# A change to a kernel

A Trainium2 kernel in raw Bass. Each change is traced through the code before it is run; then its result is given, and at the end why.

## The inputs

From the reference program:

~~~python
D_MODEL = 1024
BATCH = 1
SEQ = 128
DEPTH = 1
DEC_BATCH = 1
DEC_SEQ = 512
PAST_LEN = 128
GRID_W = 64
MIX_W = D_MODEL
LRU_W = MIX_W // 2
LRU_BLOCKS = 8
LRU_BS = LRU_W // LRU_BLOCKS
LRU_CONV = 4
LRU_PAD_L = 2
LRU_PAD_R = 1
RGLRU_C = 8.0
GLA_W = MIX_W - LRU_W
GLA_HEADS = 4
GLA_DV = GLA_W // GLA_HEADS
GLA_DK = GLA_DV // 2
GLA_QK = GLA_HEADS * GLA_DK
GLA_RANK = 16
GLA_TAU = 16.0
GLA_CHUNK = 64
N_GROUPS = 4
EXP_PER_GROUP = 4
N_EXPERTS = N_GROUPS * EXP_PER_GROUP
TOP_K_IN_GROUP = 2
D_EXPERT = 256
EPS = 1e-6
IN_SIZES = (LRU_W, LRU_W, GLA_QK, GLA_QK, GLA_W, GLA_W, 2 * GLA_RANK)
IN_SPLITS = tuple(int(s) for s in np.cumsum(IN_SIZES)[:-1])
IN_COLS = int(sum(IN_SIZES))
kernel_name = "hybrid_lru_gla_hmoe_diffusion_step"
~~~

The reference program's inputs, by name, type and shape:

~~~text
x_prompt: float32 [1, 128, 1024]
x_sample: float32 [1, 512, 1024]
state_lru: float32 [1, 1, 2, 512]
state_gla: float32 [1, 1, 2, 4, 64, 128]
c: float32 [1, 1024]
c_ctx: float32 [1024]
ada_w: float32 [1, 1024, 6144]
ada_b: float32 [1, 6144]
norm1_g: float32 [1, 1024]
w_in: float32 [1, 1024, 2592]
conv_w: float32 [1, 4, 512]
conv_b: float32 [1, 512]
lru_wr: float32 [1, 2, 8, 64, 64]
lru_br: float32 [1, 2, 512]
lru_wi: float32 [1, 2, 8, 64, 64]
lru_bi: float32 [1, 2, 512]
lru_lam: float32 [1, 2, 512]
gla_wg: float32 [1, 2, 16, 256]
gla_bg: float32 [1, 2, 256]
gla_norm_g: float32 [1, 128]
w_out: float32 [1, 1024, 1024]
norm2_g: float32 [1, 1024]
router_gw: float32 [1, 1024, 4]
router_gb: float32 [1, 4]
router_ew: float32 [1, 1024, 16]
router_eb: float32 [1, 16]
exp_w13: float32 [1, 16, 1024, 512]
exp_w2: float32 [1, 16, 256, 1024]
final_g: float32 [1024]
~~~

## The kernel

This version passes the check below. Parts that the changes do not touch are left out, as marked.

~~~python
from contextlib import ExitStack
import concourse.bass as bass
from concourse import mybir
F32 = mybir.dt.float32
I32 = mybir.dt.int32
U32 = mybir.dt.uint32
ALU = mybir.AluOpType
ACT = mybir.ActivationFunctionType
AX = mybir.AxisListType
P = 128
EPS = 1e-6
GRID_W = 64
CHUNK = 64
RGLRU_C = 8.0
GLA_TAU = 16.0
def hybrid_step(nc, x_prompt, x_sample, state_lru, state_gla, c, c_ctx, ada_w, ada_b, norm1_g, w_in,
# ... lines 17 to 19 left out
    D = x_sample.shape[2]
    NS = x_sample.shape[1]
    NP = x_prompt.shape[1]
    N = NS + NP
    KD = D // P
    NT = N // P
    ST = NS // P
    LW = lru_br.shape[2]
    LC = LW // P
    LB = lru_wr.shape[3]
    HEADS, DK, DV = state_gla.shape[3:]
    QK = HEADS * DK
# ... lines 32 to 34 left out
    SC = NS // CHUNK
    NG = router_gw.shape[2]
    NE = router_ew.shape[2]
    EG = NE // NG
    DE = exp_w2.shape[2]
    DC = DE // P
    NOV = 2 * N // P - 1
    NU = NE + NOV
    PAD = GRID_W + 3
    PADS = NS // GRID_W * PAD
    XLP = PADS + NP + 3
# ... lines 46 to 52 left out
    with ctx:
        def sb(name, shape, dt=F32):
            return ctx.enter_context(nc.sbuf_tensor(name, shape, dt))
        def sem(name):
            return ctx.enter_context(nc.semaphore(name))
        W_WORDS = KD * 512
        wring = sb("wring", [P, 3, W_WORDS])
        xres = sb("xres", [P, NT, D])
        mixT = sb("mixT", [P, KD, N])
# ... lines 62 to 64 left out
        gd = sb("gd", [P, N])
        TMPW = 12 * N + LC * XLP + LC * N + XLP + 16 * P
        tmp = sb("tmp", [P, TMPW])
# ... lines 68 to 91 left out
        S = tmp[:, o0:o0 + 4 * NST * DV].rearrange("p (g c v) -> p g c v", g=4, c=NST)
# ... lines 93 to 100 left out
        rows = [[tmp[:, 0:D], tmp[:, D:2 * D], tmp[:, 4 * N:4 * N + D], tmp[:, 4 * N + D:4 * N + 2 * D]],
                [tmp[:, 10 * N:10 * N + D], tmp[:, 10 * N + D:10 * N + 2 * D], qk[:, 0:D], qk[:, D:2 * D]]]
        o0 = 14 * N
        h2 = tmp[:, o0:o0 + 2 * D].rearrange("p (b d) -> p b d", b=2)
        h2T = tmp[:, o0 + 2 * D:o0 + 4 * D].rearrange("p (b k n) -> p b k n", b=2, k=KD)
        mtmp = tmp[:, o0 + 4 * D:o0 + 5 * D]
# ... lines 107 to 112 left out
        gx = mix_flat[:, DC * D:DC * D + 2 * D].rearrange("p (b d) -> p b d", b=2)
# ... lines 114 to 117 left out
        aT = gd[:, 0:2 * DE].rearrange("p (b k n) -> p b k n", b=2, k=DC)
# ... lines 119 to 130 left out
        A2 = sb("A2", [P, 8, KD])
# ... lines 132 to 135 left out
        eps = sb("eps", [P, 1])
        zero = sb("zero", [P, P])
        ident = sb("ident", [P, P])
        ones = sb("ones", [P, P])
        before = sb("before", [P, P])
# ... lines 141 to 146 left out
        lfin_t = sb("lfin_t", [8, P])
        dec = sb("dec", [P, 4, NC])
# ... lines 149 to 169 stand in the diff
        tokid = sb("tokid", [P, NT])
        thresholds = sb("thresholds", [P, NT - 1])
        cnt = sb("cnt", [P, 6, NE])
        eidf = sb("eidf", [P, NOV + 1])
        eidi = sb("eidi", [P, NOV + 1], I32)
        slot_tok = sb("slot_tok", [P, NU], I32)
        slot_gate = sb("slot_gate", [P, NU])
        yidx = sb("yidx", [P, 2 * NT], I32)
# ... lines 178 to 180 left out
        ms = ctx.enter_context(nc.psum_tensor("ms", [P, 2, 512], F32))
        order = []
# ... lines 183 to 194 left out
        order += [(f"g{g}", "A") for g in range(4)] + [("k1", "A"), ("q0", "A")]
        order += gates_order(2) + gates_order(3) + [("q1", "A")] + adaln(6, 7)
        order += [("v0", "A")] + turned(6, 7) + [("v1", "A")] + adaln(8, 9)
        order += [("v2", "A")] + turned(8, 9) + [("v3", "A")] + adaln(10, 11) + [("v4", "A")] + turned(10, 11)
        for g in range(4):
            order += [(f"kT{g}", "A"), (f"at{g}0", "D"), (f"at{g}1", "D"), (f"og{g}", "A"), (f"kvA{g}", "D"), (f"kvB{g}", "D")]
        for t in range(4):
# ... lines 202 to 210 stand in the diff
        def product(name):
            return ps[:, place[name] % RING, :]
        wi = w_in[0].rearrange("(k p) n -> p k n", p=P)
        aw = ada_w[0].rearrange("(k p) n -> p k n", p=P)
        wo = w_out[0].rearrange("(k p) n -> p k n", p=P)
# ... lines 216 to 225 left out
        def weights(name):
            return wring[:, slot_of[name], :].rearrange("p (k n) -> p k n", k=KD)
# ... lines 228 to 234 left out
        consts = sem("consts")
# ... lines 236 to 241 left out
        product_ready = sem("product_ready")
        took = {"A": sem("act_took"), "D": sem("dve_took")}
        sums = sem("sums")
        roots = sem("roots")
        act_chain = sem("act_chain")
        dve_chain = sem("dve_chain")
# ... lines 248 to 264 left out
        rd_ready = sem("rd_ready")
        sg_in = sem("sg_in")
        att_ready = sem("att_ready")
        oroot = sem("oroot")
        rowsT = sem("rowsT")
# ... lines 270 to 275 stand in the diff
        lfin_ready = sem("lfin_ready")
        lfinT = sem("lfinT")
        lfin_t_out = sem("lfin_t_out")
        outs = sem("outs")
        logits_ready = sem("logits_ready")
        gexp = sem("gexp")
        gready = sem("gready")
        eexp = sem("eexp")
# ... lines 284 to 291 stand in the diff
        gx_in = [sem(f"gx_in{i}") for i in range(2)]
        x_turned = sem("x_turned")
        x_taken = sem("x_taken")
        hid = sem("hid")
        silu = sem("silu")
        act_ready = sem("act_ready")
        a_turned = sem("a_turned")
        a_taken = sem("a_taken")
        y_done = sem("y_done")
# ... lines 301 to 307 stand in the diff
        pair_sum = sem("pair_sum")
        ready_out = sem("ready_out")
# ... lines 310 to 312 left out
        at, off = [], 0
# ... lines 314 to 329 left out
        def wait_taken(eng, name):
            who, n = count(name)
            eng.wait_ge(took[who], n)
        def small_part(n):
            src, rows_n = sm_parts[n]
            if len(src.shape) == 2:
                src = src.rearrange("a (b n) -> (a b) n", n=P if rows_n > 1 else src.shape[-1])
# ... lines 337 to 469 left out
        def _(pool):
            n_chain = [0]
            def link(ins):
                n_chain[0] += 1
                ins.then_inc(pool_chain, 1)
                pool.wait_ge(pool_chain, n_chain[0])
# ... lines 476 to 515 left out
            def gather(u):
                b = u % 2
                if u >= 2:
                    pool.wait_ge(x_turned, u - 1)
# ... lines 520 to 533 stand in the diff
                        pool.wait_ge(ov["tok"], i + 1)
                        pool.sem_inc(ov_turns, 1)
                        pool.indirect_dma_start(gx[:, 0, :], None, h2_d[:, :],
                                                bass.IndirectOffsetOnAxis(ap=ov_tok[:, 0:1].bitcast(U32), axis=0)) \
                            .then_inc(ov["gx"], 16)
                        pool.wait_ge(ov["out"], (i + 1) * 16)
# ... lines 540 to 549 left out
        def _(act):
            A = nc.scalar.activation
            n_chain = [0]
            def chain(ins):
                n_chain[0] += 1
                ins.then_inc(act_chain, 1)
            def settle():
                act.wait_ge(act_chain, n_chain[0])
            def ready(name):
                act.wait_ge(product_ready, place[name] + 1)
                return product(name)
# ... lines 561 to 695 left out
            def take_yl(ch):
# ... lines 697 to 699 left out
                A(gd[:, :], ready(f"yl{ch}")[:, 0:N], ACT.Gelu_apprx_tanh).then_inc(took["A"], 1)
            wait_taken(act, "kvB3")
            for t in range(NT):
                src = ready(f"o{t}")
                for h in range(HEADS):
                    col = (h % 2) * 512 + (h // 2) * DV
                    chain(A(osq[:, h * DV:(h + 1) * DV], src[:, col:col + DV], ACT.Square, accum_out=orms[:, 0, t, h:h + 1]))
                settle()
# ... lines 708 to 729 stand in the diff
                    act.wait_ge(act_ready, u - 1)
                A(sact[:, u % 2, :], ms[:, u % 2, 0:DE], ACT.Silu).then_inc(silu, 1)
# ... lines 732 to 746 left out
            act.sem_inc(moe_done, 1)
            with act.If(n_over > 0):
                with act.Fori(0, NOV) as i:
                    with act.If(n_over > i):
                        act.wait_ge(ov["hid"], i + 1)
                        A(sact[:, 0, :], ms[:, 0, 0:DE], ACT.Silu).then_inc(ov["silu"], 1)
                        act.wait_ge(ov["y"], i + 1)
                        A(ysb[:, 0, :], ps[:, 2, :], ACT.Copy).then_inc(ov["yt"], 1)
                        act.wait_ge(ov["out"], (i + 1) * 16)
# ... lines 756 to 764 stand in the diff
            mm = nc.tensor.matmul
            def start(name):
                n = place[name]
                if n >= RING:
                    wait_taken(pe, order[n - RING][0])
                return product(name)
# ... lines 771 to 774 left out
            pe.wait_ge(consts, 1)
# ... lines 776 to 866 left out
            for g in range(4):
# ... lines 868 to 890 left out
                for name, chunks in ((f"kvA{g}", range(SC)), (f"kvB{g}", range(SC, NC))):
                    dst = start(name)
                    for cn in chunks:
                        half = slice((cn % 2) * CHUNK, (cn % 2 + 1) * CHUNK)
                        col = (cn % 2) * 512 + (cn - chunks[0]) // 2 * DV
# ... lines 896 to 906 left out
            def attend(t):
                dst = start(f"o{t}")
                cols = slice(t * P, (t + 1) * P)
                for h in range(HEADS):
                    tt, hh = h // 2, h % 2
# ... lines 912 to 926 left out
            def turn_o(t):
                dst = start(f"oT{t}")
                wait_taken(pe, f"o{t}")
                for h in range(HEADS):
                    i = nc.tensor.transpose(dst[:, h * P:(h + 1) * P], otok[:, t % 2, h * DV:(h + 1) * DV], ident[:, :])
                i.then_inc(product_ready, 1)
            for t in range(4):
                attend(t)
                wait_tile(pe, "yl", t)
                project(f"yl{t}", weights("yl"), t * P)
                if t:
# ... lines 938 to 991 stand in the diff
                if u:
                    pe.wait_ge(x_taken, u)
                for k in range(KD):
                    i = nc.tensor.transpose(ps[:, 0, k * P:(k + 1) * P], gx[:, b, k * P:(k + 1) * P], ident[:, :])
# ... lines 996 to 1013 left out
            def output(u):
# ... lines 1015 to 1017 left out
                for half in range(2):
                    if u:
                        pe.wait_ge(y_taken, 2 * u - 1 + half)
                    for k in range(DC):
# ... lines 1022 to 1028 stand in the diff
            hidden(1)
            for u in range(NE):
# ... lines 1031 to 1034 left out
                if u + 2 < NE:
                    hidden(u + 2)
# ... lines 1037 to 1042 stand in the diff
                        for k in range(KD):
                            m = nc.tensor.transpose(ps[:, 0, k * P:(k + 1) * P], gx[:, 0, k * P:(k + 1) * P], ident[:, :])
                        m.then_inc(ov["xT"], 1)
                        pe.wait_ge(ov["w"], (i + 1) * 32)
                        pe.wait_ge(ov["xg"], i + 1)
                        for k in range(KD):
                            m = mm(ms[:, 0, :], xgT[:, 0, k, :], e13[0][:, k, :], start=(k == 0), stop=(k == KD - 1))
                        m.then_inc(ov["hid"], 1)
                        pe.wait_ge(ov["act"], i + 1)
# ... lines 1052 to 1063 left out
            for n, t in enumerate(PE_SUMS):
                pe.wait_ge(yg_in[t], 32)
                for half in range(2):
                    cols = slice(half * 512, (half + 1) * 512)
# ... lines 1068 to 1071 left out
        def _(dve):
            V = nc.vector
            tt_, ts_, stt = V.tensor_tensor, V.tensor_scalar, V.scalar_tensor_tensor
            n_chain = [0]
            def chain(ins):
                n_chain[0] += 1
                ins.then_inc(dve_chain, 1)
            def settle():
                dve.wait_ge(dve_chain, n_chain[0])
            def link(ins):
                chain(ins)
                settle()
            def ready(name):
                dve.wait_ge(product_ready, place[name] + 1)
                return product(name)
# ... lines 1087 to 1111 left out
                V.tensor_reduce(mod[:, 4 * j:4 * j + 4, :], src, AX.X, ALU.add).then_inc(took["D"], 1)
# ... lines 1113 to 1279 left out
            def normed_o(t):
# ... lines 1281 to 1285 left out
                src = ready(f"o{t}").rearrange("p (b n) -> p b n", b=2)[:, :, 0:2 * DV].rearrange("p b (t n) -> p t b n", t=2)
                tt_(otok[:, t % 2, :].rearrange("p (t b n) -> p t b n", t=2, b=2), src, r, ALU.mult).then_inc(took["D"], 1)
            def gated_o(t):
                m = mixT[:, LC:, t * P:(t + 1) * P]
                stt(m, ready(f"oT{t}")[:, 0:512].rearrange("p (h n) -> p h n", h=HEADS), smT[:, GN:GN + 1], m,
                    ALU.mult, ALU.mult).then_inc(took["D"], 1)
            def gate_lru(ch):
                wait_taken(dve, f"yl{ch}")
                tt_(mixT[:, ch, :], mixT[:, ch, :], gd[:, :], ALU.mult).then_inc(yl_gated, 1)
            for t in range(NT):
                normed_o(t)
                if t < 4:
# ... lines 1298 to 1361 stand in the diff
                link(V.tensor_reduce(dst.rearrange("p (i t) -> p i t", i=2), oh_scr[:, :, :, :], AX.X, ALU.add))
            def across(row):
                return row.rearrange("p (a b e) -> p a b e", a=1, b=1).to_broadcast([P, 2, NT, NE])
            def full_units(dst, src, op, n, scr):
                m = NT - 1
# ... lines 1367 to 1412 stand in the diff
                    dve.wait_ge(hid, u - 1)
                V.tensor_copy(xgT[:, u % 2, :, :].rearrange("p k n -> p (k n)"), ps[:, 0, :]).then_inc(x_taken, 1)
            def activate(u):
                b = u % 2
                dve.wait_ge(silu, u + 1)
                if u >= 2:
                    dve.wait_ge(a_turned, u - 1)
                stt(act_sb[:, b, :], sact[:, b, :], slot_gate[:, u:u + 1], ms[:, b, DE:2 * DE], ALU.mult, ALU.mult).then_inc(act_ready, 1)
            def take_a(u):
                b = u % 2
                dve.wait_ge(a_turned, u + 1)
                if u >= 2:
                    dve.wait_ge(y_done, 2 * (u - 1))
# ... lines 1426 to 1431 stand in the diff
                take_a(u)
                if u + 2 < NE:
                    take_x(u + 2)
                    activate(u + 2)
# ... lines 1436 to 1441 stand in the diff
                        V.tensor_copy(ov_tok[:, :], slot_tok[:, bass.ds(i + NE, 1)]).then_inc(ov["tok"], 1)
                        dve.wait_ge(ov["tok"], i + 1)
                        dve.wait_ge(ov["xT"], i + 1)
                        V.tensor_copy(xgT[:, 0, :, :].rearrange("p k n -> p (k n)"), ps[:, 0, :]).then_inc(ov["xg"], 1)
                        dve.wait_ge(ov["silu"], i + 1)
                        stt(act_sb[:, 0, :], sact[:, 0, :], ov_gate[:, :], ms[:, 0, DE:2 * DE], ALU.mult, ALU.mult).then_inc(ov["act"], 1)
                        dve.wait_ge(ov["aT"], i + 1)
                        V.tensor_copy(aT[:, 0, :, :].rearrange("p k n -> p (k n)"), ps[:, 1, 0:DE]).then_inc(ov["at"], 1)
                        dve.wait_ge(ov["out"], (i + 1) * 16)
# ... lines 1451 to 1453 left out
            def add_experts(t):
                seq = 0 if t < ST else 1
# ... lines 1456 to 1495 left out
~~~

## The check

Each version is built for the chip and then run in the instruction-level simulator with its race detector on. The run must end, and the outputs must be finite and agree with the reference within bounds. A version can fail by a data race, a semaphore race, a deadlock, NaN or inf, wrong values, a read of memory that it has not written, or a refusal by the build. The simulator fills memory that was never written with NaN and refuses most reads of bytes that still belong to an earlier tile.

## Change 1, to the kernel above

~~~diff
--- before.py
+++ after.py
@@ -149,21 +149,28 @@
         st = sb("st", [P, 4, NT])
         rw = sb("rw", [P, KD, NG + NE])
         rbias = sb("rbias", [P, NG + NE])
-        free = [0]
-        def scratch_of(a, b):
-            w = tmp[:, free[0]:free[0] + a * b]
-            free[0] += a * b
-            assert free[0] <= 4 * N + D
-            return w.rearrange("p (a b) -> p a b", a=a)
+        spaces = {"mid": [4 * N + 2 * D, 10 * N], "end": [14 * N + 5 * D, TMPW]}
+        def scratch_of(a, b, space="end"):
+            lo, hi = spaces[space]
+            assert lo + a * b <= hi
+            spaces[space][0] += a * b
+            return tmp[:, lo:lo + a * b].rearrange("p (a b) -> p a b", a=a)
+        sel_a = scratch_of(2 * NT, P, "mid").rearrange("p (i t) n -> p i t n", i=2)
+        rwA = scratch_of(2 * KD, NG + NE, "mid").rearrange("p (s k) n -> p s k n", s=2)
+        cb = scratch_of(2, NG + NE, "mid")
+        shifted = scratch_of(2, NG + NE, "mid")
         lg = scratch_of(NT, NG + NE)
         r4 = scratch_of(8, NT * NG).rearrange("p a (t e) -> p a t e", t=NT)
-        r16 = scratch_of(4, NT * NE).rearrange("p a (t e) -> p a t e", t=NT)
-        sel_a = scratch_of(2 * NT, P)
-        sel_b = scratch_of(2 * NT, 2 * NU)
+        r16 = scratch_of(3, NT * NE).rearrange("p a (t e) -> p a t e", t=NT)
+        csum = scratch_of(NT, NE)
+        tok_sel = scratch_of(2, NT * NE).rearrange("p a (t e) -> p a t e", t=NT)
+        gate_sel = scratch_of(2, NT * NE).rearrange("p a (t e) -> p a t e", t=NT)
         oh_scr = scratch_of(2, NT * NE).rearrange("p a (t e) -> p a t e", t=NT)
         th_scr = scratch_of(NE, NT - 1)
         rt2 = scratch_of(6, 2 * NT)
         eid_c = scratch_of(NOV, NE)
+        ov_sel_a = tmp[:, 14 * N:14 * N + 2 * NT * P].rearrange("p (n q) -> p n q", n=2 * NT)
+        ov_sel_b = tmp[:, 14 * N + 2 * NT * P:14 * N + 2 * NT * (P + 2 * NOV)].rearrange("p (n q) -> p n q", n=2 * NT)
         rt = sb("rt", [P, 8, NT])
         w4 = sb("w4", [P, NG])
         numbers = sb("numbers", [P, P])
@@ -202,9 +209,7 @@
             order += [(f"o{t}", "D"), (f"yl{t}", "A")] + [(f"oT{t - 1}", "D")] * (t > 0)
         order += [("o4", "D"), ("oT3", "D")]
         for t in range(NT):
-            order += [(f"mx{t}", "D")] + [(f"oT{NT - 1}", "D")] * (t == 0)
-            if t:
-                order += [(f"hh{t - 1}", "A")]
+            order += [(f"hh{t - 1}", "A")] * (t > 0) + [(f"mx{t}", "D")] + [(f"oT{NT - 1}", "D")] * (t == 0)
         order += [(f"hh{NT - 1}", "A")]
         place = {name: n for n, (name, _) in enumerate(order)}
         RING = 3
@@ -270,6 +275,14 @@
         rows_t_out = sem("rows_t_out")
         rows_out = sem("rows_out")
         rows_in = [sem(f"rows_in{i}") for i in range(2)]
+        mx_half = sem("mx_half")
+        x1_half = sem("x1_half")
+        turned_half = sem("turned_half")
+        rows_half = sem("rows_half")
+        router_ready = sem("router_ready")
+        shift_terms = sem("shift_terms")
+        shift_sums = sem("shift_sums")
+        h2_scaled = sem("h2_scaled")
         h2_ready = sem("h2_ready")
         h2_out = [sem(f"h2_out{i}") for i in range(2)]
         zrow_out = sem("zrow_out")
@@ -284,8 +297,11 @@
         eready = sem("eready")
         choice = sem("choice")
         ranks = sem("ranks")
-        onehots = sem("onehots")
+        placed = sem("placed")
         tables = sem("tables")
+        gates_placed = sem("gates_placed")
+        gate_table = sem("gate_table")
+        totals_ready = sem("totals_ready")
         routed = sem("routed")
         e13_in = [sem(f"e13_in{i}") for i in range(4)]
         e2_in = [sem(f"e2_in{i}") for i in range(4)]
@@ -301,7 +317,7 @@
         y_taken = sem("y_taken")
         y_out = [sem(f"y_out{i}") for i in range(2)]
         moe_done = sem("moe_done")
-        ov = {n: sem("ov_" + n) for n in ("tok", "w", "gx", "xT", "xg", "hid", "silu", "act", "aT", "at", "y", "yt", "out", "sc")}
+        ov = {n: sem("ov_" + n) for n in ("tok", "w", "gx", "xT", "xg", "hid", "silu", "act", "aT", "at", "y", "yt", "out", "made", "sel", "tab")}
         ov_turns = sem("ov_turns")
         yg_in = [sem(f"yg_in{t}") for t in range(NT)]
         fg_in = sem("fg_in")
@@ -520,14 +536,17 @@
                 pool.indirect_dma_start(gx[:, b, :], None, h2_d[:, :],
                                         bass.IndirectOffsetOnAxis(ap=slot_tok[:, u:u + 1].bitcast(U32), axis=0)) \
                     .then_inc(gx_in[b], 16)
+            for t in range(NT):
+                pool.wait_ge(h2_scaled, t + 1)
+                nc.gpsimd.tensor_tensor(h2[:, t % 2, :], h2[:, t % 2, :], rows[0 if t < ST else 1][2], ALU.add).then_inc(h2_ready, 1)
             pool.wait_ge(routed, 1)
             for i in range(2):
                 pool.wait_ge(h2_out[i], 16 * ((NT - i + 1) // 2))
             pool.wait_ge(zrow_out, 16 * (1 + NOV))
             for u in range(NE):
                 gather(u)
+            pool.wait_ge(moe_done, 1)
             n_over = pool.value_load(eidi[0:1, NOV:NOV + 1], min_val=0, max_val=NOV)
-            pool.wait_ge(moe_done, 1)
             with pool.If(n_over > 0):
                 with pool.Fori(0, NOV) as i:
                     with pool.If(n_over > i):
@@ -708,22 +727,38 @@
                 A(orms[:, 1, t, :], orms[:, 0, t, :], ACT.Sqrt, bias=eps[:, 0:1], scale=1 / DV).then_inc(oroot, 1)
                 if t < 4:
                     take_yl(t)
-            def take_rows(t):
-                if t >= 2:
+            def take_rows(t, half):
+                if t >= 2 and half == 0:
                     act.wait_ge(logits_ready, t - 1)
-                A(h2T[:, t % 2, :, :].rearrange("p k n -> p (k n)"), ready(f"hh{t}"), ACT.Copy).then_inc(took["A"], 1)
+                dst = h2T[:, t % 2, 4 * half:4 * half + 4, :].rearrange("p k n -> p (k n)")
+                if half == 0:
+                    act.wait_ge(turned_half, t + 1)
+                    A(dst, product(f"hh{t}")[:, 0:512], ACT.Copy).then_inc(rows_half, 1)
+                else:
+                    A(dst, ready(f"hh{t}")[:, 512:D], ACT.Copy).then_inc(took["A"], 1)
+            def square(t, half):
+                act.wait_ge(x1_half, 2 * t + half + 1)
+                cols = slice(512 * half, 512 * half + 512)
+                chain(A(gd[:, 0:512], xres[:, t, cols], ACT.Square, accum_out=st[:, 1 + 2 * half, t:t + 1]))
+                if half == 0:
+                    settle()
+                    chain(A(st[:, 0, t:t + 1], st[:, 1, t:t + 1], ACT.Identity, bias=eps[:, 0:1], scale=1 / D))
             for t in range(NT):
                 if t:
-                    take_rows(t - 1)
-                act.wait_ge(rd_ready, t + 1)
-                A(mtmp, xres[:, t, :], ACT.Square, accum_out=st[:, 3, t:t + 1]).then_inc(sums, 1)
-                act.wait_ge(sums, 2 + t)
-                A(rt[:, 1, t:t + 1], st[:, 3, t:t + 1], ACT.Sqrt, bias=eps[:, 0:1], scale=1 / D).then_inc(roots, 1)
-            take_rows(NT - 1)
+                    take_rows(t - 1, 0)
+                    take_rows(t - 1, 1)
+                square(t, 0)
+                if t == NT - 1:
+                    take_rows(t, 0)
+                square(t, 1)
+                if t == NT - 1:
+                    take_rows(t, 1)
+                settle()
+                A(rt[:, 1, t:t + 1], st[:, 3, t:t + 1], ACT.Sqrt, bias=st[:, 0, t:t + 1], scale=1 / D).then_inc(roots, 1)
             act.wait_ge(gready, 1)
             A(r4[:, 1, :, :], r4[:, 0, :, :], ACT.Exp).then_inc(gexp, 1)
             act.wait_ge(eready, 1)
-            A(r4[:, 4, :, :], r4[:, 3, :, :], ACT.Exp).then_inc(eexp, 1)
+            A(rt[:, 0, :], rt[:, 7, :], ACT.Exp).then_inc(eexp, 1)
             def silu_of(u):
                 act.wait_ge(hid, u + 1)
                 if u >= 2:
@@ -756,9 +791,9 @@
                         act.sem_inc(ov_turns, 1)
                     act.nop()
             for t in range(NT):
-                act.wait_ge(rd_ready, NT + t + 1)
+                act.wait_ge(rd_ready, t + 1)
                 A(yg[:, 2 * t + 1, :], xres[:, t, :], ACT.Square, accum_out=st[:, 0, t:t + 1]).then_inc(sums, 1)
-                act.wait_ge(sums, 2 + NT + t)
+                act.wait_ge(sums, 2 + t)
                 A(st[:, 2, t:t + 1], st[:, 0, t:t + 1], ACT.Sqrt, bias=eps[:, 0:1], scale=1 / D).then_inc(roots, 1)
         @block.tensor
         def _(pe):
@@ -938,54 +973,86 @@
                     turn_o(t - 1)
             attend(4)
             turn_o(3)
-            def turn_rows(t):
-                pe.wait_ge(h2_ready, t + 1)
+            def turn_rows(t, half):
+                pe.wait_ge(x1_half, 2 * t + half + 1)
                 dst = start(f"hh{t}")
-                for k in range(KD):
-                    i = nc.tensor.transpose(dst[:, k * P:(k + 1) * P], h2[:, t % 2, k * P:(k + 1) * P], ident[:, :])
-                i.then_inc(product_ready, 1)
-            def router(t):
-                wait_taken(pe, f"hh{t}")
-                for k in range(KD):
-                    i = mm(ms[:, 0, t * (NG + NE):(t + 1) * (NG + NE)], h2T[:, t % 2, k, :], rw[:, k, :],
-                           start=(k == 0), stop=(k == KD - 1))
-                i.then_inc(logits_ready, 1)
+                for k in range(4 * half, 4 * half + 4):
+                    i = nc.tensor.transpose(dst[:, k * P:(k + 1) * P], xres[:, t, k * P:(k + 1) * P], ident[:, :])
+                i.then_inc(product_ready if half else turned_half, 1)
+            def router(t, half):
+                if half:
+                    wait_taken(pe, f"hh{t}")
+                else:
+                    pe.wait_ge(rows_half, t + 1)
+                for k in range(4 * half, 4 * half + 4):
+                    i = mm(ms[:, 0, t * (NG + NE):(t + 1) * (NG + NE)], h2T[:, t % 2, k, :], rwA[:, 0 if t < ST else 1, k, :],
+                           start=(k == 0), stop=(k == KD - 1), skip_group_check=True)
+                if half:
+                    i.then_inc(logits_ready, 1)
+            def rank(t):
+                pe.wait_ge(choice, t + 1)
+                dst = ms[:, 0, 128 + t * NE:128 + (t + 1) * NE]
+                i = mm(dst, before[:, :], r16[:, 2, t, :], start=True, stop=(t == 0), skip_group_check=True)
+                if t:
+                    i = mm(dst, ones[:, :], csum[:, t - 1, :], start=False, stop=True, skip_group_check=True)
+                i.then_inc(ranks, 1)
+            def table(t):
+                pe.wait_ge(placed, t + 1)
+                for n in range(2):
+                    i = mm(ms[:, 1, 128:128 + NE], sel_a[:, n, t, :], tok_sel[:, n, t, :], start=(t == 0 and n == 0),
+                           stop=(t == NT - 1 and n == 1), skip_group_check=True)
+                if t == NT - 1:
+                    i.then_inc(tables, 1)
             wait_piece(pe, "wo0")
             wait_piece(pe, "wo1")
             pe.wait_ge(rows_t_out, 1)
             pe.wait_ge(lfin_t_out, 1)
             pe.wait_ge(yl_gated, LC)
+            def mix(t, half, ks):
+                w = weights(f"wo{half}")
+                for k in ks:
+                    i = mm(product(f"mx{t}")[:, half * 512:(half + 1) * 512], mixT[:, k, t * P:(t + 1) * P], w[:, k, :],
+                           start=(k == 0), stop=(k == KD - 1))
+                return i
             for t in range(NT):
                 wait_taken(pe, f"oT{t}")
-                dst = start(f"mx{t}")
-                for half in range(2):
-                    w = weights(f"wo{half}")
-                    for k in range(KD):
-                        i = mm(dst[:, half * 512:(half + 1) * 512], mixT[:, k, t * P:(t + 1) * P], w[:, k, :],
-                               start=(k == 0), stop=(k == KD - 1))
-                i.then_inc(product_ready, 1)
+                start(f"mx{t}")
+                mix(t, 0, range(0, 4))
+                if t:
+                    turn_rows(t - 1, 0)
+                    turn_rows(t - 1, 1)
+                if t >= 2:
+                    table(t - 2)
+                mix(t, 0, range(4, KD)).then_inc(mx_half, 1)
+                if t == 0:
+                    pe.wait_ge(shift_terms, 1)
+                    mm(ms[:, 1, 0:2 * (NG + NE)], ones[:, :], shifted[:, :, :].rearrange("p s n -> p (s n)"), start=True, stop=True) \
+                        .then_inc(shift_sums, 1)
+                if t:
+                    pe.wait_ge(router_ready, 1)
+                    router(t - 1, 0)
+                    router(t - 1, 1)
+                mix(t, 1, range(0, 6))
+                if t:
+                    rank(t - 1)
+                if t == NT - 1:
+                    turn_rows(t, 0)
+                mix(t, 1, range(6, KD)).then_inc(product_ready, 1)
                 if t == 0:
                     turn_o(NT - 1)
-                if t:
-                    turn_rows(t - 1)
-                if t >= 2:
-                    router(t - 2)
-            router(NT - 2)
-            turn_rows(NT - 1)
-            router(NT - 1)
-            pe.wait_ge(choice, 1)
-            pe.wait_ge(consts, 3)
-            chosen = r16[:, 2, :, :]
-            flat = chosen.rearrange("p t e -> p (t e)")
-            mm(ms[:, 1, 128:128 + NT * NE], before[:, :], flat, start=True, stop=False, skip_group_check=True)
-            for back in range(1, NT):
-                mm(ms[:, 1, 128 + back * NE:128 + NT * NE], ones[:, :], flat[:, 0:(NT - back) * NE], start=False,
-                   stop=(back == NT - 1), skip_group_check=True)
-            mm(ms[:, 1, 256:256 + NT * NE], ones[:, :], flat, start=True, stop=True, skip_group_check=True).then_inc(ranks, 1)
-            pe.wait_ge(onehots, 1)
+            router(NT - 1, 0)
+            table(NT - 2)
+            turn_rows(NT - 1, 1)
+            router(NT - 1, 1)
+            rank(NT - 1)
+            table(NT - 1)
+            mm(ms[:, 0, 256:256 + NE], ones[:, :], csum[:, NT - 1, :], start=True, stop=True, skip_group_check=True) \
+                .then_inc(totals_ready, 1)
+            pe.wait_ge(gates_placed, 1)
             for n in range(2 * NT):
-                i = mm(ms[:, 0, 128:128 + 2 * NU], sel_a[:, n, :], sel_b[:, n, :], start=(n == 0), stop=(n == 2 * NT - 1))
-            i.then_inc(tables, 1)
+                i = mm(ms[:, 0, 288:288 + NE], sel_a[:, n // NT, n % NT, :], gate_sel[:, n // NT, n % NT, :], start=(n == 0),
+                       stop=(n == 2 * NT - 1), skip_group_check=True)
+            i.then_inc(gate_table, 1)
             def turn_x(u):
                 b = u % 2
                 pe.wait_ge(gx_in[b], 16 * (u // 2 + 1))
@@ -1022,7 +1089,6 @@
                         i = mm(ps[:, 2, half * 512:(half + 1) * 512], aT[:, b, k, :], e2[u % 4][:, k, half * 512:(half + 1) * 512],
                                start=(k == 0), stop=(k == DC - 1))
                     i.then_inc(y_done, 1)
-            pe.wait_ge(routed, 1)
             turn_x(0)
             hidden(0)
             turn_x(1)
@@ -1037,6 +1103,10 @@
             pe.wait_ge(moe_done, 1)
             n_over = pe.value_load(eidi[0:1, NOV:NOV + 1], min_val=0, max_val=NOV)
             with pe.If(n_over > 0):
+                pe.wait_ge(ov["sel"], 1)
+                for n in range(2 * NT):
+                    m = mm(ms[:, 1, 0:2 * NOV], ov_sel_a[:, n, :], ov_sel_b[:, n, :], start=(n == 0), stop=(n == 2 * NT - 1))
+                m.then_inc(ov["tab"], 1)
                 with pe.Fori(0, NOV) as i:
                     with pe.If(n_over > i):
                         pe.wait_ge(ov["gx"], (i + 1) * 16)
@@ -1298,64 +1368,111 @@
                     gate_lru(t)
                 if t:
                     gated_o(t - 1)
-            for t in range(NT):
+            shift_scr = lg[:, :, :].rearrange("p t n -> p (t n)")
+            rwn = rw[:, :, :].rearrange("p k n -> p n k")
+            for s in range(2):
+                link(tt_(rwA[:, s, :, :].rearrange("p k n -> p n k"), rwn,
+                         A2[:, 4 * s + 2:4 * s + 3, :].to_broadcast([P, NG + NE, KD]), ALU.mult))
+                i = V.tensor_reduce(shifted[:, s, :], rwA[:, s, :, :].rearrange("p k n -> p n k"), AX.X, ALU.add)
+                if s == 0:
+                    chain(i)
+            i.then_inc(shift_terms, 1)
+            dve.wait_ge(shift_terms, 1)
+            for s in range(2):
+                i = tt_(rwA[:, s, :, :].rearrange("p k n -> p n k"), rwn,
+                        A2[:, 4 * s + 1:4 * s + 2, :].to_broadcast([P, NG + NE, KD]), ALU.mult)
+                if s == 0:
+                    chain(i)
+            i.then_inc(router_ready, 1)
+            def residual(t, half):
                 seq = 0 if t < ST else 1
-                dve.wait_ge(rows_in[seq], 16 * 4)
-                if t:
-                    dve.wait_ge(sums, 1 + t)
-                stt(mtmp, ready(f"mx{t}"), 1.0, rows[seq][0], ALU.mult, ALU.mult).then_inc(took["D"], 1)
-                wait_taken(dve, f"mx{t}")
-                if t == 0:
-                    gated_o(NT - 1)
-                tt_(xres[:, t, :], xres[:, t, :], mtmp, ALU.add).then_inc(rd_ready, 1)
+                cols = slice(512 * half, 512 * half + 512)
+                if half == 0:
+                    dve.wait_ge(rows_in[seq], 16 * 4)
+                    dve.wait_ge(mx_half, t + 1)
+                    link(tt_(mtmp[:, cols], product(f"mx{t}")[:, cols], rows[seq][0][:, cols], ALU.mult))
+                else:
+                    tt_(mtmp[:, cols], ready(f"mx{t}")[:, cols], rows[seq][0][:, cols], ALU.mult).then_inc(took["D"], 1)
+                    wait_taken(dve, f"mx{t}")
+                    if t == 0:
+                        gated_o(NT - 1)
+                tt_(xres[:, t, cols], xres[:, t, cols], mtmp[:, cols], ALU.add).then_inc(x1_half, 1)
+            def normed_rows(t):
+                seq = 0 if t < ST else 1
                 dve.wait_ge(roots, 2 + t)
                 link(V.reciprocal(rt[:, 2, t:t + 1], rt[:, 1, t:t + 1]))
                 if t >= 2:
                     dve.wait_ge(h2_out[t % 2], 16 * (t // 2))
-                    wait_taken(dve, f"hh{t - 2}")
-                link(stt(h2[:, t % 2, :], xres[:, t, :], rt[:, 2, t:t + 1], rows[seq][1], ALU.mult, ALU.mult))
-                tt_(h2[:, t % 2, :], h2[:, t % 2, :], rows[seq][2], ALU.add).then_inc(h2_ready, 1)
-            dve.wait_ge(logits_ready, NT)
-            lgv = ms[:, 0, 0:NT * (NG + NE)].rearrange("p (t e) -> p t e", t=NT)
-            b20 = rbias[:, :].rearrange("p (a e) -> p a e", a=1).to_broadcast([P, NT, NG + NE])
-            link(tt_(lg[:, :, :], lgv, b20, ALU.add))
+                dve.wait_ge(x1_half, 2 * t + 2)
+                stt(h2[:, t % 2, :], xres[:, t, :], rt[:, 2, t:t + 1], rows[seq][1], ALU.mult, ALU.mult).then_inc(h2_scaled, 1)
             def bc(ap, n):
                 return ap.rearrange("p (t a) -> p t a", a=1).to_broadcast([P, NT, n])
-            w4b = w4[:, :].rearrange("p (a e) -> p a e", a=1).to_broadcast([P, NT, NG])
             def first_max(dst, src, mx, scratch):
+                top = rt[:, 6, 0:1]
                 link(V.tensor_reduce(mx, src, AX.X, ALU.max))
-                link(tt_(scratch, src, bc(mx, NG), ALU.is_equal))
-                link(tt_(scratch, scratch, w4b, ALU.mult))
-                link(V.tensor_reduce(rt[:, 7, :], scratch, AX.X, ALU.max))
-                link(tt_(dst, scratch, bc(rt[:, 7, :], NG), ALU.is_equal))
-            first_max(r4[:, 2, :, :], lg[:, :, 0:NG], rt[:, 3, :], r4[:, 1, :, :])
+                link(stt(scratch, src, mx, w4[:, :], ALU.is_equal, ALU.mult))
+                link(V.tensor_reduce(top, scratch, AX.X, ALU.max))
+                link(ts_(dst, scratch, top, None, ALU.is_equal))
+            def by_group(ap):
+                return ap.rearrange("p (g e) -> p g e", g=NG)
+            def choose(t):
+                seq = 0 if t < ST else 1
+                dve.wait_ge(logits_ready, t + 1)
+                link(stt(lg[:, t, :], ms[:, 0, t * (NG + NE):(t + 1) * (NG + NE)], rt[:, 2, t:t + 1], cb[:, seq, :], ALU.mult, ALU.add))
+                first_max(r4[:, 2, t, :], lg[:, t, 0:NG], rt[:, 3, t:t + 1], r4[:, 7, t, :])
+                group = r4[:, 2, t, :].rearrange("p (g a) -> p g a", a=1).to_broadcast([P, NG, EG])
+                link(tt_(by_group(oh_scr[:, 0, t, :]), by_group(lg[:, t, NG:]), group, ALU.mult))
+                le = r4[:, 3, t, :]
+                link(V.tensor_reduce(le, oh_scr[:, 0, t, :].rearrange("p (g e) -> p e g", g=NG), AX.X, ALU.add))
+                first_max(r4[:, 5, t, :], le, rt[:, 4, t:t + 1], r4[:, 7, t, :])
+                link(stt(r4[:, 4, t, :], r4[:, 5, t, :], -3.0e38, le, ALU.mult, ALU.add))
+                first_max(r4[:, 6, t, :], r4[:, 4, t, :], rt[:, 5, t:t + 1], r4[:, 7, t, :])
+                pair = r4[:, 5:7, t, :].rearrange("p i (a e) -> p i a e", a=1).to_broadcast([P, 2, NG, EG])
+                link(tt_(r16[:, 0:2, t, :].rearrange("p i (g e) -> p i g e", g=NG), pair,
+                         r4[:, 2, t, :].rearrange("p (i g a) -> p i g a", i=1, a=1).to_broadcast([P, 2, NG, EG]), ALU.mult))
+                tt_(r16[:, 2, t, :], r16[:, 0, t, :], r16[:, 1, t, :], ALU.add).then_inc(choice, 1)
+                chain(ts_(tok_sel[:, :, t, :], r16[:, 0:2, t, :], tokid[:, t:t + 1], None, ALU.mult))
+                dve.wait_ge(choice, t + 1)
+                if t:
+                    chain(tt_(csum[:, t, :], csum[:, t - 1, :], r16[:, 2, t, :], ALU.add))
+                else:
+                    chain(V.tensor_copy(csum[:, 0, :], r16[:, 2, 0, :]))
+            rank, number, base, beyond, pos, unit = (rt2[:, n, :] for n in range(6))
+            def put(t):
+                dve.wait_ge(ranks, t + 1)
+                rk = ms[:, 0, 128 + t * NE:128 + (t + 1) * NE].rearrange("p (a e) -> p a e", a=1).to_broadcast([P, 2, NE])
+                link(tt_(oh_scr[:, :, t, :], r16[:, 0:2, t, :], rk, ALU.mult))
+                mine = rank.rearrange("p (i t) -> p t i", i=2)[:, t, :]
+                link(V.tensor_reduce(mine, oh_scr[:, :, t, :], AX.X, ALU.add))
+                tt_(sel_a[:, :, t, :], numbers[:, :].rearrange("p (a n) -> p a n", a=1).to_broadcast([P, 2, P]),
+                    mine.rearrange("p (i a) -> p i a", a=1).to_broadcast([P, 2, P]), ALU.is_equal).then_inc(placed, 1)
+            dve.wait_ge(consts, 3)
+            for t in range(NT):
+                residual(t, 0)
+                if t == 0:
+                    dve.wait_ge(shift_sums, 1)
+                    link(tt_(cb[:, :, :], ms[:, 1, 0:2 * (NG + NE)].rearrange("p (s n) -> p s n", s=2),
+                             rbias[:, :].rearrange("p (a e) -> p a e", a=1).to_broadcast([P, 2, NG + NE]), ALU.add))
+                if t:
+                    choose(t - 1)
+                    put(t - 1)
+                residual(t, 1)
+                normed_rows(t)
+            choose(NT - 1)
+            put(NT - 1)
             tt_(r4[:, 0, :, :], lg[:, :, 0:NG], bc(rt[:, 3, :], NG), ALU.subtract).then_inc(gready, 1)
-            le = lg[:, :, NG:]
-            def by_group(ap):
-                return ap.rearrange("p t (g e) -> p t g e", g=NG)
-            group = r4[:, 2, :, :].rearrange("p t (g a) -> p t g a", a=1).to_broadcast([P, NT, NG, EG])
-            def outer(dst, e4):
-                link(tt_(by_group(dst), e4.rearrange("p t (a e) -> p t a e", a=1).to_broadcast([P, NT, NG, EG]), group, ALU.mult))
-            link(tt_(by_group(r16[:, 0, :, :]), by_group(le), group, ALU.mult))
-            link(V.tensor_reduce(r4[:, 5, :, :], r16[:, 0, :, :].rearrange("p t (g e) -> p t e g", g=NG), AX.X, ALU.add))
-            link(V.tensor_reduce(rt[:, 4, :], r4[:, 5, :, :], AX.X, ALU.max))
-            tt_(r4[:, 3, :, :], r4[:, 5, :, :], bc(rt[:, 4, :], EG), ALU.subtract).then_inc(eready, 1)
+            tt_(rt[:, 7, :], rt[:, 5, :], rt[:, 4, :], ALU.subtract).then_inc(eready, 1)
+            dve.wait_ge(tables, 1)
+            ts_(slot_tok[:, 0:NE], ms[:, 1, 128:128 + NE], float(N), None, ALU.add).then_inc(routed, 1)
             dve.wait_ge(gexp, 1)
+            dve.wait_ge(eexp, 1)
             link(V.tensor_reduce(rt[:, 5, :], r4[:, 1, :, :], AX.X, ALU.add))
-            link(V.reciprocal(rt[:, 5, :], rt[:, 5, :]))
-            dve.wait_ge(eexp, 1)
-            ex = r4[:, 4, :, :]
-            first_max(r4[:, 5, :, :], ex, rt[:, 0, :], r4[:, 7, :, :])
-            link(stt(ex, r4[:, 5, :, :], -2.0, ex, ALU.mult, ALU.add))
-            first_max(r4[:, 6, :, :], ex, rt[:, 1, :], r4[:, 7, :, :])
-            link(tt_(rt[:, 2, :], rt[:, 0, :], rt[:, 1, :], ALU.add))
-            link(V.reciprocal(rt[:, 2, :], rt[:, 2, :]))
+            link(ts_(rt[:, 2, :], rt[:, 0, :], 1.0, None, ALU.add))
             link(tt_(rt[:, 2, :], rt[:, 2, :], rt[:, 5, :], ALU.mult))
-            for i2 in range(2):
-                chain(tt_(rt[:, i2, :], rt[:, i2, :], rt[:, 2, :], ALU.mult))
-            outer(r16[:, 0, :, :], r4[:, 5, :, :])
-            outer(r16[:, 1, :, :], r4[:, 6, :, :])
-            tt_(r16[:, 2, :, :], r16[:, 0, :, :], r16[:, 1, :, :], ALU.add).then_inc(choice, 1)
+            link(V.reciprocal(rt[:, 6, :], rt[:, 2, :]))
+            link(tt_(rt[:, 7, :], rt[:, 6, :], rt[:, 0, :], ALU.mult))
+            gates_of = rt[:, 6:8, :].rearrange("p i (t a) -> p i t a", a=1).to_broadcast([P, 2, NT, NE])
+            tt_(gate_sel[:, :, :, :], r16[:, 0:2, :, :], gates_of, ALU.mult).then_inc(gates_placed, 1)
             oh = r16[:, 0:2, :, :]
             def pick(dst, what):
                 link(tt_(oh_scr[:, :, :, :], oh, what, ALU.mult))
@@ -1367,46 +1484,30 @@
                 link(tt_(scr, src.rearrange("p (n a) -> p n a", a=1).to_broadcast([P, n, m]),
                          thresholds[:, :].rearrange("p (a m) -> p a m", a=1).to_broadcast([P, n, m]), op))
                 link(V.tensor_reduce(dst, scr, AX.X, ALU.add))
-            pick(rt2[:, 1, :], across(numbers[:, 0:NE]))
-            dve.wait_ge(ranks, 1)
-            totals = ms[:, 1, 256:256 + NT * NE].rearrange("p (t e) -> p e t", t=NT)
-            link(V.tensor_reduce(cnt[:, 0, :], totals, AX.X, ALU.add))
-            full_units(cnt[:, 1, :], cnt[:, 0, :], ALU.is_gt, NE, th_scr[:, 0:NE, :])
-            link(V.tensor_tensor_scan(cnt[:, 2, :], ones[:, 0:NE], cnt[:, 1, :], 0.0, ALU.mult, ALU.add))
-            link(stt(cnt[:, 3, :], cnt[:, 2, :], float(NE - 1), cnt[:, 1, :], ALU.add, ALU.subtract))
-            rk = ms[:, 1, 128:128 + NT * NE].rearrange("p (a t e) -> p a t e", a=1, t=NT).to_broadcast([P, 2, NT, NE])
-            rank, number, base, beyond, pos, unit = (rt2[:, n, :] for n in range(6))
-            pick(rank, rk)
-            pick(base, across(cnt[:, 3, :]))
-            full_units(beyond, rank, ALU.is_ge, 2 * NT, th_scr[:, 0:2 * NT, :])
-            link(stt(pos, beyond, -float(P), rank, ALU.mult, ALU.add))
-            link(tt_(base, base, beyond, ALU.add))
-            link(tt_(base, base, number, ALU.subtract))
-            link(stt(base, beyond, 1.0, base, ALU.min, ALU.mult))
-            link(tt_(unit, number, base, ALU.add))
-            def each(col, n):
-                return col.rearrange("p (c a) -> p c a", a=1).to_broadcast([P, 2 * NT, n])
-            def rows_of(row, n):
-                return row.rearrange("p (a n) -> p a n", a=1).to_broadcast([P, 2 * NT, n])
-            link(tt_(sel_a[:, :, :], rows_of(numbers[:, :], P), each(pos, P), ALU.is_equal))
-            link(tt_(sel_b[:, :, NU:2 * NU], rows_of(numbers[:, 0:NU], NU), each(unit, NU), ALU.is_equal))
-            tok = tokid[:, :].rearrange("p (a t b) -> p a t b", a=1, b=1).to_broadcast([P, 2, NT, NU])
-            link(tt_(sel_b[:, :, 0:NU].rearrange("p (i t) u -> p i t u", i=2), sel_b[:, :, NU:2 * NU].rearrange("p (i t) u -> p i t u", i=2), tok, ALU.mult))
-            gates_of = rt[:, 0:2, :].rearrange("p i t -> p (i t)")
-            tt_(sel_b[:, :, NU:2 * NU], sel_b[:, :, NU:2 * NU], each(gates_of, NU), ALU.mult).then_inc(onehots, 1)
-            link(stt(rank, unit, float(P), pos, ALU.mult, ALU.add))
-            chain(V.tensor_copy(yidx[:, :], rank))
-            link(tt_(eid_c[:, :, :], cnt[:, 2, :].rearrange("p (a e) -> p a e", a=1).to_broadcast([P, NOV, NE]),
-                     numbers[:, 0:NOV].rearrange("p (n a) -> p n a", a=1).to_broadcast([P, NOV, NE]), ALU.is_le))
-            link(V.tensor_reduce(eidf[:, 0:NOV], eid_c[:, :, :], AX.X, ALU.add))
-            link(ts_(eidf[:, 0:NOV], eidf[:, 0:NOV], float(NE - 1), None, ALU.min))
-            link(V.tensor_copy(eidf[:, NOV:NOV + 1], cnt[:, 2, NE - 1:NE]))
-            chain(V.tensor_copy(eidi[:, :], eidf[:, :]))
-            dve.wait_ge(tables, 1)
-            chain(ts_(slot_tok[:, :], ms[:, 0, 128:128 + NU], float(N), None, ALU.add))
-            settle()
-            V.tensor_copy(slot_gate[:, :], ms[:, 0, 128 + NU:128 + 2 * NU]).then_inc(routed, 1)
-            dve.wait_ge(routed, 1)
+            dve.wait_ge(totals_ready, 1)
+            link(V.tensor_copy(cnt[:, 0, :], ms[:, 0, 256:256 + NE]))
+            dve.wait_ge(gate_table, 1)
+            chain(V.tensor_copy(slot_gate[:, 0:NE], ms[:, 0, 288:288 + NE]))
+            def count_units():
+                pick(number, across(numbers[:, 0:NE]))
+                full_units(cnt[:, 1, :], cnt[:, 0, :], ALU.is_gt, NE, th_scr[:, 0:NE, :])
+                link(V.tensor_tensor_scan(cnt[:, 2, :], ones[:, 0:NE], cnt[:, 1, :], 0.0, ALU.mult, ALU.add))
+                link(stt(cnt[:, 3, :], cnt[:, 2, :], float(NE - 1), cnt[:, 1, :], ALU.add, ALU.subtract))
+                pick(base, across(cnt[:, 3, :]))
+                full_units(beyond, rank, ALU.is_ge, 2 * NT, th_scr[:, 0:2 * NT, :])
+                link(stt(pos, beyond, -float(P), rank, ALU.mult, ALU.add))
+                link(tt_(base, base, beyond, ALU.add))
+                link(tt_(base, base, number, ALU.subtract))
+                link(stt(base, beyond, 1.0, base, ALU.min, ALU.mult))
+                link(tt_(unit, number, base, ALU.add))
+                link(stt(number, unit, float(P), pos, ALU.mult, ALU.add))
+                chain(V.tensor_copy(yidx[:, :], number))
+                link(tt_(eid_c[:, :, :], cnt[:, 2, :].rearrange("p (a e) -> p a e", a=1).to_broadcast([P, NOV, NE]),
+                         numbers[:, 0:NOV].rearrange("p (n a) -> p n a", a=1).to_broadcast([P, NOV, NE]), ALU.is_le))
+                link(V.tensor_reduce(eidf[:, 0:NOV], eid_c[:, :, :], AX.X, ALU.add))
+                link(ts_(eidf[:, 0:NOV], eidf[:, 0:NOV], float(NE - 1), None, ALU.min))
+                link(V.tensor_copy(eidf[:, NOV:NOV + 1], cnt[:, 2, NE - 1:NE]))
+                link(V.tensor_copy(eidi[:, :], eidf[:, :]))
             def take_x(u):
                 dve.wait_ge(x_turned, u + 1)
                 if u >= 2:
@@ -1426,6 +1527,7 @@
                 V.tensor_copy(aT[:, b, :, :].rearrange("p k n -> p (k n)"), ps[:, 1, 0:DE]).then_inc(a_taken, 1)
             take_x(0)
             take_x(1)
+            count_units()
             activate(0)
             activate(1)
             for u in range(NE):
@@ -1436,6 +1538,24 @@
             dve.wait_ge(moe_done, 1)
             n_over = dve.value_load(eidi[0:1, NOV:NOV + 1], min_val=0, max_val=NOV)
             with dve.If(n_over > 0):
+                def each(col, n):
+                    return col.rearrange("p (c a) -> p c a", a=1).to_broadcast([P, 2 * NT, n])
+                def rows_of(row, n):
+                    return row.rearrange("p (a n) -> p a n", a=1).to_broadcast([P, 2 * NT, n])
+                tt_(ov_sel_a[:, :, :], rows_of(numbers[:, :], P), each(pos, P), ALU.is_equal).then_inc(ov["made"], 1)
+                tt_(ov_sel_b[:, :, NOV:2 * NOV], rows_of(numbers[:, NE:NU], NOV), each(unit, NOV), ALU.is_equal) \
+                    .then_inc(ov["made"], 1)
+                dve.wait_ge(ov["made"], 2)
+                tok = tokid[:, :].rearrange("p (a t b) -> p a t b", a=1, b=1).to_broadcast([P, 2, NT, NOV])
+                tt_(ov_sel_b[:, :, 0:NOV].rearrange("p (i t) u -> p i t u", i=2),
+                    ov_sel_b[:, :, NOV:2 * NOV].rearrange("p (i t) u -> p i t u", i=2), tok, ALU.mult).then_inc(ov["made"], 1)
+                dve.wait_ge(ov["made"], 3)
+                tt_(ov_sel_b[:, :, NOV:2 * NOV], ov_sel_b[:, :, NOV:2 * NOV], each(rt[:, 6:8, :].rearrange("p i t -> p (i t)"), NOV),
+                    ALU.mult).then_inc(ov["sel"], 1)
+                dve.wait_ge(ov["tab"], 1)
+                ts_(slot_tok[:, NE:NU], ms[:, 1, 0:NOV], float(N), None, ALU.add).then_inc(ov["made"], 1)
+                V.tensor_copy(slot_gate[:, NE:NU], ms[:, 1, NOV:2 * NOV]).then_inc(ov["made"], 1)
+                dve.wait_ge(ov["made"], 5)
                 with dve.Fori(0, NOV) as i:
                     with dve.If(n_over > i):
                         V.tensor_copy(ov_gate[:, :], slot_gate[:, bass.ds(i + NE, 1)])
~~~

### Trace

1. Hunks in order.
- Scratch moves to "mid" and "end" of `tmp`, `sel_a` with it; new `rwA`, `cb`, `shifted`, `csum`, `tok_sel`, `gate_sel`; `ov_sel_a/b` lie over `h2`/`h2T`.
- `order`: `hh{t-1}` now precedes `mx{t}` (ring of 3 `ps` slots).
- New semaphores; `onehots` and ov "sc" go.
- Pool adds `rows[..][2]` into `h2`; `value_load` moves after `moe_done`.
- ACT: halved `take_rows`, `square` into `gd`, `st`; `sums` and `rd_ready` counts lowered.
- PE: halved `turn_rows`, `router`, `mix`; new `rank` (ms bank 0), `table` (ms bank 1), shift, totals and gate matmuls; `pe.wait_ge(routed, 1)` removed; overflow table.
- DVE: `rwA`, `residual`, `choose`, `put`, `count_units`, overflow selectors.

2. Sizes: D=1024, N=640, NT=5, ST=4, KD=8, NG=4, NE=16, NOV=9, XLP=536+131=667. TMPW=7680+2668+2560+667+2048=15623. "mid" is 4608..6400, 1792 words; need 1280+320+40+40=1680. "end" is 14080..15623, 1543 words; need 100+160+240+80+480+64+60+144=1328. Both fit. `ov_sel` ends at 8960+1460, inside `tmp`. Semaphores grow by about 13; the total cannot be formed.

3. Ring. With o4=a: oT3 a+1, mx0 a+2, oT4 a+3, hh0 a+4, mx1 a+5, hh1 a+6, mx2 a+7, hh2 a+8, mx3 a+9, hh3 a+10, mx4 a+11, hh4 a+12. `product_ready` increments: mx0, oT4, hh0 (`turn_rows(0,1)`), mx1, …, hh3, mx4, hh4, which matches. ACT takes hh0..hh4 and DVE takes mx0, oT4, mx1.., both in order.
Slot waits: mx1 waits mx0, hh1 oT4, mx2 hh0, hh2 mx1, mx3 hh1, hh3 mx2, mx4 hh2, hh4 mx3. Does `start(mx2)` block? hh0 is taken after PE trip 1, so no. `start(hh4)` needs mx3 taken, done before `x1_half` 8, and `turn_rows(4,0)` waits 9.

4. Deadlock, trip t=1. PE `turn_rows(0,·)` needs `x1_half` 1, 2: DVE `residual(0,1)` needs mx0 and oT4 from PE trip 0. `router(0,·)` needs ACT `take_rows(0,·)`, which follow Sqrt(0), needing only `x1_half` 2. `rank(0)` needs `choice` 1: DVE runs `normed_rows(0)`, `residual(1,0)` (`mx_half` 2, issued earlier), `choose(0)` (`logits_ready` 1). `put(0)` needs `ranks` 1, issued before mx1 completes. Trip 4: `turn_rows(4,0)`, ACT `take_rows(4,0)`, `router(4,0)`, `table(3)` (`placed` 4), `turn_rows(4,1)` (`x1_half` 10) all resolve. `h2_out` comes from SP lines left out. No cycle appears.

5. Half reads of `ps`: each slot is two banks; DVE reads `mx` columns 0:512 after `mx_half` while PE writes 512:1024, a different bank. The same split holds for `hh`.

6. Bank ms[:,1]. The shift matmul writes 0:40; DVE reads it after `shift_sums`; `table(0)` waits `placed` 1, later on DVE than the linked `cb`. The group has `start` only at t=0,n=0 and nothing else writes the bank until `tables`. The removed `routed` wait: `turn_x(0)` waits `gx_in`, and pool gathers only after `routed`, so the `slot_tok` read is covered.

7. Bank ms[:,0], written-bits. The Trainium skill, PSUM page: `first_mm` clears the bits of the whole bank. PE order: router(0) both halves, rank(0), router(1), …, rank(3), router(4,0), table(3) in bank 1, router(4,1), rank(4). Is any `start=True` in bank 0 between router(4,0) and router(4,1)? `rank(3)` is issued in trip 4, before both. Each group is contiguous within its bank.

8. Bank ms[:,0], engine overlap during routing. `choose(t)` reads after `logits_ready` t+1; next PE write `rank(t)` waits `choice` t+1, later in a linked chain. `put(t)` reads after `ranks`; next write router(t+1,0) follows `table(t-1)` only, but also `turn_rows(t+1,·)`, waiting `x1_half` 2t+4, raised by `residual(t+1,1)` after `put(t)`'s linked read. For t=3: `router(4,0)` is issued before `table(3)`, after `turn_rows(4,0)` (`x1_half` 9, raised before `choose(3)`) and `rows_half` 5. DVE `put(3)` reads columns 176:192 after `ranks` 4; PE `router(4,0)` writes columns 80:100 after `ranks` 4 and `rows_half` 5. Nothing orders the two: same bank, disjoint columns. The same page says different addresses of one bank and quadrant still collide. This is a PSUM bank conflict.

9. Totals and gates. `table(4)` waits `placed` 5, so the totals matmul follows `put(4)`. The gate matmuls wait `gates_placed`; DVE then does `dve.wait_ge(totals_ready, 1)` and copies 256:272 while PE writes 288:304 of the same bank; the `gate_table` wait comes after that copy. A second unordered PE write against a DVE read in bank 0.

10. `hidden(0)` writes ms[:,0,:] over 256:304. Its waits are left out; `take_x(0)` raises `x_taken` after the `slot_gate` copy on DVE, which is chained but not settled.

11. `csum` and `tok_sel`. `csum[t]` is written by `chain(...)` after `choice` t+1. `rank(t+1)` reads it after `choice` t+2, with settles in between. `table(t)` and the totals matmul follow `placed`, after `put`'s links. Ordered. `csum[t-1]` read on DVE follows many settles.

12. `rwA` rewrite: the second loop follows `wait_ge(shift_terms, 1)`, raised by the last reduce; the s=0 reduce was settled by the s=1 link. PE reads after `router_ready`, attached to s=1 only; the s=0 write is an earlier DVE instruction. Earlier users of "mid" are in lines left out.

13. ACT `square`: Square halves both write `gd[:,0:512]`. Half 0 is settled, half 1 settles before Sqrt, so the writes are ordered. `gd` was read by `gate_lru`, earlier on DVE than `x1_half`. Variance is st3/D+(st1/D+eps), correct. `h2T[t%2]` reuse waits `logits_ready` t-1. `rt[:,0,:]` Exp follows `eready`. `rt[:,5,:]` is overwritten after `eexp`, which follows its read.

14. `residual`: `mtmp` halves are disjoint; rewriting at t+1 follows `dve.wait_ge(x1_half, 2t+2)`. Pool's add waits `h2_scaled`, SBUF operands only; DVE's reuse waits `h2_out`. Gates: 1/((1+e)·Σ) and e times it, equal to the former values. `sums` 2+t and `rd_ready` t+1 match the removed five increments each.

15. `eidi` is written in `count_units` before `activate(0)`, so before `moe_done`; SP's uses of `eidi` and Pool's of `yidx` are left out.

16. Weighing. No deadlock or value fault was found. Two accesses in bank ms[:,0] lack any ordering on the printed lines: `router(4,0)` against `put(3)`'s read, met first, and the gate matmuls against the totals copy. Columns are disjoint, so a pass remains possible if only bytes are compared; with bank conflicts counted as races, the forecast is a data race.

Verdict before the run: it fails with a data race (chance of passing: 27 in 100).

### Result

The version failed with a data race.

~~~text
PsumBankConflict: PSUM bank conflict (core 0): PE WRITE(ms) and the earlier DVE READ(ms) both use PSUM bank 6, partitions 0-31, and nothing orders them: the earlier instruction is DVE instruction #354 and engine PE is only synchronized with DVE instructions through #351.
Prior Instruction I-3636 : DVE TensorTensor wait:S[ranks]>=4 out=[dt.float32@tmp_set+15028:[[15623, 128], [80, 2], [1, 16]]] in=[dt.float32@tmp_set+14388:[[15623, 128], [80, 2], [1, 16]], dt.float32@ms_set+176:[[1024, 128], [0, 2], [1, 16]]] op=AluOpType.mult  update:S[dve_chain]++1
Current Instruction I-2288 :  PE Matmult wait:S[rows_half]>=5 out=[dt.float32@ms_set+80:[[1024, 128], [1, 20]]] in=[dt.float32@tmp_set+6048:[[15623, 128], [1, 20]], dt.float32@tmp_set+11008:[[15623, 128], [1, 128]]] start_tensor_calc=True stop_tensor_calc=False tile_size=(128, 128) tile_position=(0, 0) 
~~~

## Trying a fix

Step 8 found it: PE's write at `ms` column 80, wait `rows_half` 5, is `router(4,0)`; DVE #354, reading column 176 after `ranks` 4, is `put(3)`; PE knows DVE only through #351. The repair owes that write `placed` 4. Step 9's gate matmuls against the totals copy need the same cure.

~~~diff
--- before.py
+++ after.py
@@ -1041,6 +1041,6 @@
                 if t == 0:
                     turn_o(NT - 1)
+            table(NT - 2)
             router(NT - 1, 0)
-            table(NT - 2)
             turn_rows(NT - 1, 1)
             router(NT - 1, 1)
@@ -1486,6 +1486,6 @@
                 link(V.tensor_reduce(dst, scr, AX.X, ALU.add))
             dve.wait_ge(totals_ready, 1)
+            dve.wait_ge(gate_table, 1)
             link(V.tensor_copy(cnt[:, 0, :], ms[:, 0, 256:256 + NE]))
-            dve.wait_ge(gate_table, 1)
             chain(V.tensor_copy(slot_gate[:, 0:NE], ms[:, 0, 288:288 + NE]))
             def count_units():
~~~

`table(3)` now takes `placed` 4, raised after `put(3)`'s linked read, before `router(4,0)` writes. It needs only `ranks` 4, issued in trip 4, so no cycle arises; its matmuls are in bank 1 and split no group. The totals copy now follows the last gate matmul, whose `gates_placed` DVE raised earlier. Semaphore and space totals stay unchanged. The main risk is a later fault resting on left-out lines, such as `hidden(0)`'s waits or earlier users of "mid". Chance of passing: 76 in 100.

The patched version passed the check.

The run confirms that the check accepts both orders; it was not run on a chip, and the totals hunk was not tested alone. Swapping the two tail calls cures the reported conflict. It gives up running `router(4,0)` beside `put(3)`, and the totals copy now waits for the gate matmuls; copying before `gates_placed` is raised would also do. "It needs only `ranks` 4" is false: `put(3)` also follows `mx_half` 5 and `logits_ready` 4, both raised in trip 4.

## Why change 1 failed

The rule is in the message and in the Trainium skill, "PSUM — Partial Sum Buffer": two engines on one bank and quadrant collide even at different addresses. A chip would be harmed when the two overlap, with `PSUM_COLLISION` and wrong reads (not run).

Before the change, DVE read the logits after `logits_ready` had reached NT, and the next PE write to `ms[:, 0]` waited `onehots`. The ranks and totals lay in `ms[:, 1]`, written in full before the single `ranks` increment.

The trace in hindsight. Step 8 decided it, naming the exact pair and columns. It holds one false clause: "router(t+1,0) follows `table(t-1)` only". For t = 0 to 2 it is issued in trip t+2 after `table(t)`, which waits `placed` t+1; the clause is true for t = 3 alone. Step 1 is also wrong to name `h2T`: `ov_sel_a` and `ov_sel_b` span words 8960 to 10420, inside `h2`, which runs to 11008; this has no bearing on the fault. Step 3's "`hh0` is taken after PE trip 1" gives the time loosely: `router(0, 1)` waits within trip 1 until `hh0` is taken, so its answer about `start(mx2)` holds.

The result settles the doubt in step 16: the check counts bank conflicts at disjoint columns. The printed strides of 15623 confirm step 2's TMPW. Step 9's second conflict stands in the failing code but was not reported (not run alone); the patched version does not have it. Steps 4, 10, 12 and 15 rested on left-out lines.

To carry over. When a change lets two engines use one PSUM bank in the same quadrant, even in different columns, find for each such pair of accesses the wait that puts one after the other. It may be a wait of the write for the read, as for `router(4,0)`, or of the read for the write, as for the totals copy. Check the peeled tail separately, because its issue order can differ from the loop's and put the covering wait after the write.
